# A change to a kernel

A Trainium2 kernel in raw Bass. Each change is traced through the code before it is run; then its result is given, and at the end why.

## The inputs

From the reference program:

~~~python
D_MODEL = 1024
BATCH = 1
SEQ = 1024
DEPTH = 2
CTX_LEN = 256
GRID_W = 64
N_MIXERS = 3
ROPE_BASE = 10000.0
EPS = 1e-6
BLOCK = 128
A_HEADS = 16
A_KV_HEADS = 4
A_GROUP = A_HEADS // A_KV_HEADS
A_HEAD_DIM = D_MODEL // A_HEADS
A_WIDTH = A_HEADS * A_HEAD_DIM
A_KV_WIDTH = A_KV_HEADS * A_HEAD_DIM
A_IN = 2 * A_WIDTH + 2 * A_KV_WIDTH
WINDOW = 128
B_HEADS = 16
B_NOPE = 64
B_ROPE = 32
B_V = 64
B_Q_LORA = D_MODEL // 2
B_KV_LORA = D_MODEL // 4
B_WIDTH = B_HEADS * B_V
B_IN = B_Q_LORA + B_KV_LORA + B_ROPE + B_WIDTH
C_INNER = 2 * D_MODEL
C_HEAD_DIM = 64
C_HEADS = C_INNER // C_HEAD_DIM
C_GROUPS = 4
C_HPG = C_HEADS // C_GROUPS
C_STATE = 128
C_CONV_K = 3
C_CHUNK = 128
C_CONV_DIM = C_INNER + 2 * C_GROUPS * C_STATE
C_IN = C_INNER + C_CONV_DIM + 2 * C_HEADS
DT_MIN = 1e-3
DT_MAX = 1e-1
F32 = jnp.float32
PLE_DIM = 256
RET_HEADS = 4
RET_HEAD_DIM = 128
SB_HEADS = 4
SB_HEAD_DIM = 128
RET_WIDTH = RET_HEADS * RET_HEAD_DIM
SB_WIDTH = SB_HEADS * SB_HEAD_DIM
def setup_inputs(seed=0):
    out = dict(first_inputs(seed))
    for name, value in second_inputs(seed + 1).items():
        if name != "x":
            out[name + "_2"] = value
    return out
def setup_inputs(seed=0):
    import zlib
    import numpy as np
    out = dict(_drawn_inputs(seed))
    spreads = {}
    factors = {'ctx': 3.677,
     'ada_b': 6.358,
     'norm_g': 8.0,
     'a_sink': 8.0,
     'b_q_norm': 8.0,
     'b_w_uq': 3.401,
     'b_kv_norm': 8.0,
     'rwkv_w1_2': 21.515,
     'rwkv_w2_2': 8.0,
     'rwkv_a0_2': 4.103,
     'rwkv_a1_2': 3.935,
     'rwkv_a2_2': 3.957,
     'rwkv_lnx_bias_2': 8.0}
    for name, (base, spread) in spreads.items():
        noise = np.random.default_rng([zlib.crc32(name.encode()), seed]).standard_normal(out[name].shape)
        drawn = base * np.exp(spread * noise) if base else spread * noise
        out[name] = __import__('jax').numpy.asarray(drawn.astype(out[name].dtype))
    for name, factor in factors.items():
        out[name] = (out[name] * factor).astype(out[name].dtype)
    return out
~~~

## The kernel

This version passes the check below. Parts that the changes do not touch are left out, as marked.

~~~python
import math
from contextlib import ExitStack, contextmanager
import numpy as np
import concourse.bass as bass
from concourse import mybir
from concourse.alu_op_type import AluOpType as ALU
F32 = mybir.dt.float32
ACT = mybir.ActivationFunctionType
AX = mybir.AxisListType
P = 128
D = 1024
KD = D // P
CTX_TILES, X_TILES = 2, 8
# ... lines 14 to 16 left out
A_HEADS, A_KV, A_DIM = 16, 4, 64
A_KEYS_X = 3 * P + CTX_TILES * P
A_PADDED = ALL_TILES + 2
B_HEADS, B_NOPE, B_ROPE, B_V = 16, 64, 32, 64
B_QK = B_NOPE + B_ROPE
B_QL, B_KVL = 512, 256
B_KEYS = ALL_TILES * P
R_HEADS, R_DIM = 4, 128
W_HEADS, W_DIM, W_CHUNK = 16, 64, 64
LORA = 64
# ... lines 27 to 92 left out
    def did(self, instruction, signal=None):
# ... lines 94 to 103 left out
class Weights:
    def __init__(self, nc, mem, name, sources, room=None):
# ... lines 106 to 108 left out
    def load(self, sp, names=None):
        for n in self.sources if names is None else names:
            shape, source = self.sources[n]
            sp.dma_start(self.at[n][:, :, :] if len(shape) == 3 else self.at[n][:, :, :, :], source).then_inc(self.arrived[n], 16)
class Columns:
# ... lines 114 to 116 left out
    def load(self, sp, i):
        sp.dma_start(self.at[i % 2], self.sources[i]).then_inc(self.arrived[i % 2], 16)
# ... lines 119 to 122 left out
class Ahead:
    def __init__(self, nc, mem, name, core, x, bank, gain, shift, rows, final=None):
        sem = lambda n: nc.alloc_semaphore(f"{name}_{n}")
        self.core, self.x, self.bank, self.gain, self.shift, self.final = core, x, bank, gain, shift, final
        self.squares, self.xn = rows
        self.stat = mem.enter_context(nc.sbuf_tensor(f"{name}_stat", [P, 2], F32))
        self.stat_steps, self.normed, self.xn_made, self.xT_made, self.steps, self.constants_in = (
            sem(n) for n in ("stat_steps", "normed", "xn_made", "xT_made", "steps", "constants_in"))
        self.norms = 1 if final is None else 2
    def act(self, act, x_made):
        one_table(act)
        act.wait_ge(*x_made)
        for n in range(self.norms):
            if n:
                act.wait_ge(self.normed, 1)
            act.activation(self.squares, self.x, ACT.Square, accum_out=self.stat[:, 0:1]).then_inc(self.stat_steps, 1)
            act.wait_ge(self.stat_steps, n * 3 + 1)
            act.activation(self.stat[:, 1:2], self.stat[:, 0:1], ACT.Ln, scale=1.0 / D, bias=self.core.eps[:, :]).then_inc(self.stat_steps, 1)
            act.wait_ge(self.stat_steps, n * 3 + 2)
            act.activation(self.stat[:, 1:2], self.stat[:, 1:2], ACT.Exp, scale=-0.5).then_inc(self.stat_steps, 1)
    def dve_scale(self, dve, constants):
        dve.wait_ge(self.constants_in, constants * 16)
        if self.final is not None:
            dve.wait_ge(self.stat_steps, 3)
            dve.scalar_tensor_tensor(self.x, self.x, self.stat[:, 1:2], self.final, ALU.mult, ALU.mult).then_inc(self.normed, 1)
            dve.wait_ge(self.normed, 1)
        dve.wait_ge(self.stat_steps, self.norms * 3)
        dve.tensor_scalar(self.xn, self.x, self.stat[:, 1:2], None, ALU.mult).then_inc(self.xn_made, 1)
    def pe_transpose(self, pe):
        pe.wait_ge(self.xn_made, 1)
        for k in range(KD):
            last = pe.transpose(self.bank[:, k * P:(k + 1) * P], self.xn[:, k * P:(k + 1) * P], self.core.ident)
        last.then_inc(self.xT_made, 1)
    def dve_columns(self, dve, read):
        dve.wait_ge(self.xT_made, 1)
        dve.wait_ge(*read)
        h = self.core.hT
        dve.tensor_tensor(h, self.bank.rearrange("p (k t) -> p k t", k=KD), fan(self.gain, P), ALU.mult).then_inc(self.steps, 1)
        if self.shift is not None:
            dve.wait_ge(self.steps, 1)
            dve.tensor_tensor(h, h, fan(self.shift, P), ALU.add).then_inc(self.steps, 1)
class Front:
    def __init__(self, nc, mem, name, core, gain, shift, psum, one_row=False, hT=None):
        self.gain, self.shift, self.psum = gain, shift, psum
        self.ident, self.eps = core.ident, core.eps
        self.per = 1 if shift is None else 2
        self.xn = mem.enter_context(nc.sbuf_tensor(f"{name}_xn", [P, D], F32))
        self.junk = self.xn if one_row else mem.enter_context(nc.sbuf_tensor(f"{name}_squares", [P, D], F32))
        self.hT = mem.enter_context(nc.sbuf_tensor(f"{name}_hT", [P, KD, P], F32)) if hT is None else hT
        self.stat = mem.enter_context(nc.sbuf_tensor(f"{name}_stat", [P, 2], F32))
        self.stat_steps = nc.alloc_semaphore(f"{name}_stat_steps")
        self.xn_made = nc.alloc_semaphore(f"{name}_xn_made")
        self.xT_made = nc.alloc_semaphore(f"{name}_xT_made")
        self.hT_made = nc.alloc_semaphore(f"{name}_hT_made")
    def act_stat(self, act, i, x):
        act.wait_ge(self.xn_made, i)
        act.activation(self.junk[:, :], x, ACT.Square, accum_out=self.stat[:, 0:1]).then_inc(self.stat_steps, 1)
        act.wait_ge(self.stat_steps, i * 3 + 1)
        act.activation(self.stat[:, 1:2], self.stat[:, 0:1], ACT.Ln, scale=1.0 / D, bias=self.eps[:, :]).then_inc(self.stat_steps, 1)
        act.wait_ge(self.stat_steps, i * 3 + 2)
        act.activation(self.stat[:, 1:2], self.stat[:, 1:2], ACT.Exp, scale=-0.5).then_inc(self.stat_steps, 1)
    def dve_scale(self, dve, i, x):
        dve.wait_ge(self.stat_steps, i * 3 + 3)
        dve.wait_ge(self.xT_made, i)
        dve.tensor_scalar(self.xn[:, :], x, self.stat[:, 1:2], None, ALU.mult).then_inc(self.xn_made, 1)
    def pe_transpose(self, pe, i):
        pe.wait_ge(self.xn_made, i + 1)
        pe.wait_ge(self.hT_made, i * self.per)
        for k in range(KD):
            last = pe.transpose(self.psum[:, k * P:(k + 1) * P], self.xn[:, k * P:(k + 1) * P], self.ident)
        last.then_inc(self.xT_made, 1)
    def dve_columns(self, dve, i, used=None):
        dve.wait_ge(self.xT_made, i + 1)
        if used is not None:
            dve.wait_ge(*used)
        xT = self.psum.rearrange("p (k t) -> p k t", k=KD)
        dve.tensor_tensor(self.hT[:, :, :], xT, fan(self.gain, P), ALU.mult).then_inc(self.hT_made, 1)
        if self.shift is None:
            return
        dve.wait_ge(self.hT_made, i * 2 + 1)
        dve.tensor_tensor(self.hT[:, :, :], self.hT[:, :, :], fan(self.shift, P), ALU.add).then_inc(self.hT_made, 1)
# ... lines 204 to 212 left out
class Core:
    def __init__(self, nc, mem):
# ... lines 215 to 222 left out
        self.hT = mem.enter_context(nc.sbuf_tensor("columns", [P, KD, P], F32))[:, :, :]
    def banks(self, first, n=1):
        return self.psum[:, first * BANK:(first + n) * BANK]
def columns_of(row):
    return row.rearrange("(k p) -> p k", p=P)
def weight_blocks(w):
    return w.rearrange("(k p) n -> p k n", p=P)
# ... lines 230 to 235 left out
        last = pe.matmul(bank[thin_rows(k % THIN), 0:n], left[:, :, k], right[:, k, :], start=(k < THIN), stop=(k + THIN >= KD))
    last.then_inc(done, 1)
def modulation(nc, core, a, hT, w_q, q_in, x_in):
    BLOCKS = 2 * D // BANK
    PER = BANK // P
    with ExitStack() as mem:
        sb = lambda name, shape: mem.enter_context(nc.sbuf_tensor(name, shape, F32))
        cond, sig = sb("cond", [P, 2, KD]), sb("cond_sigmoid", [P, 2, KD])
        bias, rows, norm = sb("ada_bias", [2, 2 * D]), sb("ada_rows", [P, 2 * D]), sb("ada_norm", [P, KD])
# ... lines 245 to 344 left out
class LaterModulation:
    WIDTH = 256
    PER = 256 // P
    CHUNKS = [(0, c) for c in range(8, 12)] + [(1, c) for c in range(12)]
    def __init__(self, nc, mem, core, a, rows_out):
        sb = lambda n, shape: mem.enter_context(nc.sbuf_tensor(f"later_{n}", shape, F32))
        sem = lambda n: nc.alloc_semaphore(f"later_{n}")
        self.core, self.a, self.rows_out = core, a, rows_out
        self.slots, self.bias = sb("slots", [P, 2, KD, self.WIDTH]), sb("bias", [2, 2, self.WIDTH])
        self.rows, self.sums, self.norm = sb("rows", [P, 2, self.WIDTH]), sb("sums", [2, 2, self.WIDTH]), sb("norm", [P, KD])
        self.slot_in = [sem(f"slot_in{k}") for k in range(2)]
        self.norm_in, self.zeroed, self.used, self.rows_made, self.turned, self.sums_made, self.modulated = (
            sem(n) for n in ("norm_in", "zeroed", "used", "rows_made", "turned", "sums_made", "modulated"))
# ... lines 358 to 363 left out
    def sp_load(self, sp, n):
        if n >= len(self.CHUNKS):
            return
        layer, c = self.CHUNKS[n]
# ... lines 368 to 374 left out
    def sp_store(self, sp, n):
        if n not in self.gates:
            return
        layer, c = self.CHUNKS[n]
# ... lines 379 to 392 left out
        rows = self.rows[:, n % 2, :]
# ... lines 394 to 418 left out
    def dve_columns(self, dve):
        core, part = self.core, 2 * KD
        dve.wait_ge(self.norm_in, 16)
        dve.wait_ge(self.turned, self.CHUNKS.index((1, 7)) + 1)
        by_cond = lambda n: self.col_bank[:, n * part:(n + 1) * part].rearrange("p (k n) -> p n k", n=2)
        dve.scalar_tensor_tensor(core.gain[:, 1, :, :], by_cond(1), 1.0, self.norm[:, :].unsqueeze(1).broadcast_to([P, 2, KD]), ALU.add,
                                 ALU.mult).then_inc(self.modulated, 1)
        dve.tensor_copy(core.shift[:, 1, :, :], by_cond(0)).then_inc(self.modulated, 1)
# ... lines 427 to 437 left out
def window_qkv(nc, core, a, qT, kT, v, w_q, q_in, x_in, hT, hT_dram, mask, mask_in, sink_rows, sink_in):
    name = "wq"
    NT, H, KV = ALL_TILES, A_HEADS, A_KV * A_DIM
    with ExitStack() as mem:
        sb = lambda n, shape: mem.enter_context(nc.sbuf_tensor(f"{name}_{n}", shape, F32))
# ... lines 443 to 591 left out
def window_attend(nc, core, a, qT, kT, v, o, mask, mask_in, sink_rows, sink_in, prefetch):
    name = "wa"
    SCALE = A_DIM ** -0.5
    H, PAIRS = A_HEADS, WINDOW_PAIRS
    blocks_of = lambda t: ([t] if t < CTX_TILES else ([t - 1] if t > CTX_TILES else []) + [t])
    key_tiles = lambda t: [0, 1] if t < CTX_TILES else blocks_of(t) + [0, 1] + ([t + 1] if t + 1 < ALL_TILES else [])
    U = ALL_TILES * PAIRS
    tile, pair = lambda u: u // PAIRS, lambda u: u % PAIRS
    tiles = lambda u: key_tiles(tile(u))
    with ExitStack() as mem:
        sb = lambda n, shape: mem.enter_context(nc.sbuf_tensor(f"{name}_{n}", shape, F32))
# ... lines 603 to 607 left out
        (sink_made, s_made, s_read, neg_made, p_made, pT_made, pT_moved, fifth_made, fifth_moved, pv_made, oT_moved,
         over_steps, over_made, back_read) = (nc.alloc_semaphore(f"{name}_{n}") for n in (
# ... lines 610 to 774 left out
def gate_and_project(nc, core, name, o, o_from, tiles, weights, late, columns, gate_rows, next_tile, next_gain, next_shift, following, later=None, final=None):
    with ExitStack() as mem:
        sb = lambda n, shape: mem.enter_context(nc.sbuf_tensor(f"{name}_{n}", shape, F32))
# ... lines 778 to 782 left out
        gate_in, g_made, silu_made, og_made, ogT_made, ogT_read, y_made, y_steps = (
            nc.alloc_semaphore(f"{name}_{n}") for n in (
# ... lines 785 to 792 left out
        if final is not None:
            final_gain, norm_columns = sb("final_gain", [P, D]), sb("norm_columns", [P, KD])
            next_gain = norm_columns[:, :]
        ahead = Ahead(nc, mem, f"{name}_next", core, core.x[:, next_tile, :], core.banks(0, 2), next_gain, next_shift, scratch,
# ... lines 797 to 800 left out
        CHUNKS = 0 if later is None else len(later.CHUNKS)
# ... lines 802 to 955 left out
def latent_projections(nc, core, a, q_dram, qr_dram, k_dram, kr_dram, v_dram, hT, hT_dram, w_cq, w_cq_in, pair0, pair0_in):
    name = "lp"
    H, PAIRS = B_HEADS, B_HEADS // 2
    QB, VB = B_QL // P, B_KVL // P
    LATENTS, GROUP, QUADS = B_QL + B_KVL + B_ROPE, 4, B_HEADS * B_ROPE // P
    TILES = [CTX_TILES + t for t in range(X_TILES)] + list(range(CTX_TILES))
    STEPS = len(TILES)
# ... lines 963 to 986 left out
    with ExitStack() as mem:
        sb = lambda n, shape: mem.enter_context(nc.sbuf_tensor(f"{name}_{n}", shape, F32))
# ... lines 989 to 1008 left out
        with nc.Block() as block:
            @block.sync
            def _(sp):
# ... lines 1012 to 1024 left out
                def moved(r):
# ... lines 1026 to 1327 left out
def latent_attention(nc, core, q_dram, qr_dram, k_dram, kr_dram, v_dram, o, pair0, prefetch):
    name = "la"
    H, K, QT = B_HEADS, B_KEYS, X_TILES
    KT = K // P
    SCALE = B_QK ** -0.5
    GROUPS_OF_PAIR, PAIRS = QT // 2, H // 2
    G, FILLS, BLOCKS = PAIRS * (QT // 2), 4 * KT // 4, 4
    CHUNKS = [slice(c, min(c + BANK, K)) for c in range(0, K, BANK)]
# ... lines 1336 to 1338 left out
    with ExitStack() as mem:
        sb = lambda n, shape: mem.enter_context(nc.sbuf_tensor(f"{name}_{n}", shape, F32))
# ... lines 1341 to 1348 left out
        kr_in, s_made, top_made, neg_made, p_made, pT_made, o_made, oT_moved, back_made, inverse_made, back_read = (
            nc.alloc_semaphore(f"{name}_{n}") for n in (
# ... lines 1351 to 1359 left out
        with nc.Block() as block:
            @block.sync
            def _(sp):
                values_of = v_dram.rearrange("(t p) n -> p t n", p=P)
                def load(p):
                    slot = p % 2
                    done = pair_in[slot]
                    both = lambda t: t[2 * p:2 * p + 2].rearrange("h d t -> (h d) t")
                    sp.dma_start(qT[:, slot, :], both(q_dram)).then_inc(done, 16)
                    sp.dma_start(kT[:, slot, :], both(k_dram)).then_inc(done, 16)
                    for h in range(2):
                        for i in range(2):
                            rows = slice(unit(h, i) * B_ROPE, (unit(h, i) + 1) * B_ROPE)
                            sp.dma_start(qr[rows, slot, :], qr_dram[2 * p + h]).then_inc(done, 16)
                    sp.dma_start(v[:, slot, :, :], values_of[:, :, 2 * p * B_V:(2 * p + 2) * B_V]).then_inc(done, 16)
# ... lines 1375 to 1463 left out
            def _(pe):
# ... lines 1465 to 1508 left out
                for g in range(-1, G + 1):
                    ahead, here, behind = g + 1 < G, 0 <= g < G, g >= 1
# ... lines 1511 to 1541 left out
def retention(nc, core, a, weights, next_weights, o, hT_dram):
    name = "ret"
    H, W = R_HEADS, R_HEADS * R_DIM
    cd = [float(np.exp(np.float32(P) * np.log(np.float32(1.0 - 2.0 ** (-5.0 - h))))) for h in range(H)]
    with ExitStack() as mem:
        sb = lambda n, shape: mem.enter_context(nc.sbuf_tensor(f"{name}_{n}", shape, F32))
# ... lines 1548 to 1552 left out
        norm_columns, gn_gain, gn_eps = sb("norm_columns", [P, KD]), sb("gn_gain", [P, W]), sb("gn_eps", [P, 1])
# ... lines 1554 to 1557 left out
        front = Front(nc, mem, name, core, norm_columns[:, :], None, core.banks(0, 2), hT=core.hT)
# ... lines 1559 to 1734 left out
def stick_projections(nc, core, a, weights, hT_dram, o, qT, kT, v):
    name = "sp"
    H, W = R_HEADS, R_HEADS * R_DIM
    LAST, CHUNK = X_TILES - 1, X_TILES // 2
    order = [LAST] + list(range(LAST))
    with ExitStack() as mem:
        hT = mem.enter_context(nc.sbuf_tensor(f"{name}_hT", [P, KD, CHUNK * P], F32))
        w_v, w_g, w_q, w_k = (weights.at[f"w{n}"] for n in range(4))
        hT_in = [nc.alloc_semaphore(f"{name}_hT_in{t}") for t in range(CHUNK)]
        zv_made, zg_made, v_moved, g_moved, turned_made, turned_moved = (
            nc.alloc_semaphore(f"{name}_{n}") for n in ("zv_made", "zg_made", "v_moved", "g_moved", "turned_made", "turned_moved"))
# ... lines 1746 to 1748 left out
        with nc.Block() as block:
            @block.sync
            def _(sp):
                def load(t):
                    sp.dma_start(hT[:, :, columns(t)], hT_dram[t]).then_inc(hT_in[t % CHUNK], 16)
# ... lines 1754 to 1760 left out
            def _(act):
                for n, t in enumerate(order):
# ... lines 1763 to 1765 left out
                    act.activation(o[:, t, W:], g_banks[n % 2], ACT.Silu).then_inc(g_moved, 1)
            @block.vector
            def _(dve):
                for n, (c, h, which) in enumerate(turns):
                    if n == len(turns) // 2:
                        dve.wait_ge(zg_made, order.index(CHUNK - 1) + 1)
                        dve.tensor_copy(hT[:, :, columns(LAST)], core.hT).then_inc(hT_in[LAST % CHUNK], 16)
# ... lines 1773 to 1810 left out
def stick_breaking(nc, core, a, o, qT, kT, v, room, prefetch):
    name = "sk"
    H, N = R_HEADS, X_TILES * P
    SCALE = R_DIM ** -0.5
    CHUNK, ROWS = BANK // P, 3
# ... lines 1816 to 1819 left out
    with ExitStack() as mem:
        sb = lambda n, shape: mem.enter_context(nc.sbuf_tensor(f"{name}_{n}", shape, F32))
# ... lines 1822 to 1824 left out
        (mask_in, z_made, soft_steps, relu_made, summed, arg_made, w_made, turned, moved, pv_done, o_read) = (
            nc.alloc_semaphore(f"{name}_{n}") for n in (
# ... lines 1827 to 1835 left out
        with nc.Block() as block:
# ... lines 1837 to 1841 left out
            def _(act):
                one_table(act)
                def softplus_part(u):
# ... lines 1845 to 1851 left out
                    act.activation(soft_of(u), soft_of(u), ACT.Ln, bias=1.0).then_inc(soft_steps, 1)
# ... lines 1853 to 1855 left out
                def move(u):
                    for n, blocks in enumerate(chunks_of(u)):
# ... lines 1858 to 1861 left out
                        act.activation(wT[:, g % 2, 0:len(blocks) * P], turn_bank(g)[:, 0:len(blocks) * P], ACT.Copy).then_inc(moved, 1)
# ... lines 1863 to 1872 left out
            def _(dve):
# ... lines 1874 to 1878 left out
                def sum_behind(u):
                    dve.wait_ge(soft_steps, (u + 1) * SOFT)
                    dve.wait_ge(relu_made, u + 1)
                    dve.tensor_tensor_scan(row_of(u)[:, ::-1], soft_of(u)[:, ::-1], row_of(u)[:, ::-1], 0.0, ALU.add, ALU.add).then_inc(summed, 1)
# ... lines 1883 to 1899 left out
            def _(pe):
# ... lines 1901 to 1910 left out
                def turn(u):
                    pe.wait_ge(w_made, u + 1)
                    for n, blocks in enumerate(chunks_of(u)):
                        g = first_chunk[u] + n
                        if g >= 2:
                            pe.wait_ge(moved, g - 1)
# ... lines 1917 to 1919 left out
                def outputs(u):
# ... lines 1921 to 1923 left out
                    for n, blocks in enumerate(chunks_of(u)):
                        g = first_chunk[u] + n
                        pe.wait_ge(moved, g + 1)
                        for m, t in enumerate(blocks):
# ... lines 1928 to 1932 left out
                for u in range(len(units)):
                    if u + 2 <= LAST:
                        scores(u + 2)
                    turn(u)
# ... lines 1937 to 1943 stand in the diff
        sb = lambda n, shape: mem.enter_context(nc.sbuf_tensor(f"{name}_{n}", shape, F32))
        wo0, wo1, wg0, wg1, wp = (weights.at[n] for n in ("wo0", "wo1", "wg0", "wg1", "wp"))
        p_rows, pT_all, pT = sb("p_rows", [P, X_TILES, PD * P]), sb("pT_all", [P, X_TILES, PD * P]), sb("pT", [P, PD, P])
        oT, xT, sig, add = sb("oT", [P, KD, P]), sb("xT", [P, KD, P]), sb("sig", [P, D]), sb("add", [P, D])
        o_row, x_row = sb("o_row", [P, D]), sb("x_row", [P, D])
        (p_in, o_first_in, o_rest_in, o_copied, x_copied, oT_made, oT_moved, y_made, x_summed, xT_made, xT_moved, g_made, sig_made,
         p_transposed, p_moved, pT_copied, pp_made, steps_sem) = (
            nc.alloc_semaphore(f"{name}_{n}") for n in (
                "p_in", "o_first_in", "o_rest_in", "o_copied", "x_copied", "oT_made", "oT_moved", "y_made", "x_summed", "xT_made", "xT_moved",
                "g_made", "sig_made", "p_transposed", "p_moved", "pT_copied", "pp_made", "steps"))
        x = lambda i: core.x[:, i + CTX_TILES, :]
        oT_banks, y_banks, xT_banks, g_banks = (core.banks(n, 2) for n in (0, 2, 4, 6))
        pp_banks = core.banks(4, 2)
# ... lines 1957 to 1962 stand in the diff
            @block.sync
            def _(sp):
                if rows is not None:
                    row_tiles = rows.rearrange("(t p) d -> p t d", p=P)
                    sp.dma_start(o[:, 0:2, :], row_tiles[:, 0:2, :]).then_inc(o_first_in, 16)
                    weights.load(sp, ("wo0", "wo1"))
                sp.dma_start(p_rows[:, :, :], a["p_2"][layer, 0].rearrange("(t p) d -> p t d", p=P)).then_inc(p_in, 16)
# ... lines 1970 to 1975 stand in the diff
                if final is not None:
                    sp.dma_start(gain[:, :], final[0].partition_broadcast(P)).then_inc(gain_in, 16)
                    with sp.Fori(0, X_TILES) as i:
                        hold(sp, normed, i + 1)
                        sp.dma_start(final[1][bass.ds(i * P, P), :], x(i)).then_inc(stored, 16)
                    sp.wait_ge(stored, X_TILES * 16)
            @block.scalar
            def _(act):
                def copy_o(i):
                    act.wait_ge(oT_made, i)
                    act.activation(o_row[:, :], o[:, i, :], ACT.Copy).then_inc(o_copied, 1)
                def move_oT(i):
                    act.wait_ge(oT_made, i + 1)
                    act.wait_ge(y_made, i)
                    act.activation(oT[:, :, :], blocks(oT_banks), ACT.Copy).then_inc(oT_moved, 1)
                def gate(i):
# ... lines 1992 to 1994 left out
                    act.wait_ge(steps_sem, i * STEPS)
# ... lines 1996 to 2004 left out
                def norm(i):
                    act.wait_ge(steps_sem, (i + 1) * STEPS)
# ... lines 2007 to 2009 left out
                    act.activation(stat[:, 1:2], stat[:, 0:1], ACT.Ln, scale=1.0 / D, bias=core.eps[:, :]).then_inc(stat_steps, 1)
# ... lines 2011 to 2031 left out
                if rows is not None:
                    act.wait_ge(o_rest_in, 16)
                tile(0, False)
# ... lines 2035 to 2040 stand in the diff
                copy_x(X_TILES - 1)
                move_xT(X_TILES - 1)
                if final is not None:
                    norm(X_TILES - 2)
                gate(X_TILES - 1)
                if final is not None:
                    norm(X_TILES - 1)
            @block.vector
            def _(dve):
                def residual(i):
                    dve.wait_ge(y_made, i + 1)
                    dve.tensor_tensor(x(i), x(i), y_banks, ALU.add).then_inc(x_summed, 1)
                def gate(i):
                    steps = Steps(dve, steps_sem, STEPS, i)
                    dve.wait_ge(sig_made, i + 1)
                    dve.wait_ge(pp_made, i + 1)
                    steps.did(dve.tensor_tensor(add[:, :], sig[:, :], pp_banks, ALU.mult))
                    steps.settle()
                    steps.did(dve.tensor_tensor(x(i), x(i), add[:, :], ALU.add))
# ... lines 2060 to 2070 left out
                if final is not None:
                    dve.wait_ge(gain_in, 16)
                tile(0, False)
                with dve.Fori(1, X_TILES - 2) as i:
# ... lines 2075 to 2081 stand in the diff
                if final is not None:
                    norm(X_TILES - 1)
            @block.tensor
            def _(pe):
                def transpose_o(i):
                    pe.wait_ge(o_copied, i + 1)
                    pe.wait_ge(oT_moved, i)
                    for k in range(KD):
                        last = pe.transpose(oT_banks[:, k * P:(k + 1) * P], o_row[:, k * P:(k + 1) * P], core.ident)
                    last.then_inc(oT_made, 1)
                def output(i):
                    pe.wait_ge(oT_moved, i + 1)
                    pe.wait_ge(x_summed, i)
                    product(pe, y_banks[:, 0:BANK], oT[:, :, :], wo0[:, :, :])
                    product(pe, y_banks[:, BANK:], oT[:, :, :], wo1[:, :, :], y_made)
                def transpose_x(i):
                    pe.wait_ge(x_copied, i + 1)
                    pe.wait_ge(steps_sem, i * STEPS)
# ... lines 2100 to 2111 left out
                pe.wait_ge(oT_moved, 1)
# ... lines 2113 to 2128 left out
                pe.wait_ge(weights.arrived["wp"], 16)
                with pe.Fori(0, X_TILES - 2) as i:
                    transpose_o(i + 2)
                    gate(i)
# ... lines 2133 to 2138 stand in the diff
    name = "rp"
    STREAMS = 6
    LO = LORA
    R, K, V, G, W, A = range(STREAMS)
    ORDER = (W, A, K, R, V, G)
    OUTPUTS = (K, A, R, W, V, G)
    with ExitStack() as mem:
        sb = lambda n, shape: mem.enter_context(nc.sbuf_tensor(f"{name}_{n}", shape, F32))
        w_last = sb("w_last", [P, 2, KD, D])
        w = {n: [first.at[f"{part}{half}"][:, :, :] for half in range(2)] for n, part in ((K, "k"), (R, "r"))}
        w.update({n: [w_last[:, s, :, half * BANK:(half + 1) * BANK] for half in range(2)] for s, n in enumerate((V, G))})
        w_down, w_up, hidden = sb("w_down", [P, 2, KD, LO]), sb("w_up", [LO + 1, 2, D]), sb("hidden", [LO + 1, 2, P])
# ... lines 2151 to 2162 stand in the diff
        DIFF = 3
# ... lines 2164 to 2176 stand in the diff
                with sp.Fori(0, X_TILES) as i:
                    for m, n in enumerate(OUTPUTS):
                        hold(sp, moved, i * STREAMS + (m + 1))
                        sp.dma_start(raw[n][bass.ds(i * P, P), :], rows[:, m % 2, :]).then_inc(stored[m % 2], 16)
                for parity in range(2):
# ... lines 2182 to 2188 stand in the diff
                    act.activation(hidden[0:LO, 0, :], down_banks[0], ACT.Tanh).then_inc(down_moved, 1)
                    act.wait_ge(down_made, i * 2 + 2)
                    act.activation(hidden[0:LO, 1, :], down_banks[1], ACT.Copy).then_inc(down_moved, 1)
                    for m, n in enumerate(OUTPUTS):
                        act.wait_ge(out_made, i * STREAMS + (m + 1))
                        act.wait_ge(stored[m % 2], (i * (STREAMS // 2) + m // 2) * 16)
# ... lines 2195 to 2201 stand in the diff
            @block.vector
            def _(dve):
                dve.memset(last[:, :, :], 0.0)
# ... lines 2205 to 2213 stand in the diff
                    steps.did(dve.tensor_copy(last[:, :, :], hT[:, :, P - 1:P]))
                    steps.end()
                    dve.wait_ge(diff_steps, (i + 1) * DIFF)
                def mix(i, j):
# ... lines 2218 to 2224 stand in the diff
                    for j in (2, 3):
                        dve.wait_ge(down_made, i * 2 + (j - 1))
                        mix(i, j)
# ... lines 2228 to 2260 stand in the diff
                        mm.then_inc(down_made, 1)
                    else:
                        m = OUTPUTS.index(n)
                        if n in w_in:
                            pe.wait_ge(w_in[n], 16)
                        else:
                            for half in range(2):
                                pe.wait_ge(first.arrived[f"{'k' if n == K else 'r'}{half}"], 16)
                        pe.wait_ge(moved, i * STREAMS + max(m - 1, 0))
                        product(pe, out_banks[m % 2][:, 0:BANK], mixed[:, j % 2, :, :], w[n][0])
# ... lines 2271 to 2276 stand in the diff
                        mm = pe.matmul(out_banks[m % 2][:, c:c + BANK], hidden[:, q, :], w_up[:, q, c:c + BANK], start=True, stop=True)
                    mm.then_inc(out_made, 1)
                def tile(i, ahead):
                    first_product(i, 0)
                    first_product(i, 1)
                    first_product(i, 2)
                    second_product(i, A)
                    first_product(i, 3)
# ... lines 2285 to 2291 stand in the diff
                tile(X_TILES - 1, False)
def rwkv_scan(nc, core, a, raw, y_dram):
    name = "rs"
    NT, H, N, PAIRS, CHUNKS = X_TILES, W_HEADS, W_DIM, W_HEADS // 2, P // W_CHUNK
    C = W_CHUNK
    LEVELS, GROUPS, GH = 5, 4, W_HEADS // 4
    QUADS, ITEMS = W_HEADS // 4, 8
    UNITS = LEVELS * GROUPS
    with ExitStack() as mem:
        sb = lambda n, shape: mem.enter_context(nc.sbuf_tensor(f"{name}_{n}", shape, F32))
# ... lines 2302 to 2309 left out
        A = sb("A", [P, 3, H, 2, C])
        inv, Z = sb("inverse", [P, 2, H, C]), sb("Z", [P, H, C])
        T, TT = inv[:, 0, :, :], inv[:, 1, :, :]
        U, G, HmT, S = sb("U", [P, H, N]), sb("G", [P, H, N]), sb("HmT", [P, CHUNKS, PAIRS, C]), sb("S", [P, PAIRS, N])
# ... lines 2314 to 2326 left out
        q = {n: nc.alloc_semaphore(f"{name}_{n}") for n in SIGNALS}
        kb_in, v_in = ([nc.alloc_semaphore(f"{name}_{n}{s}") for s in range(2)] for n in ("kb_in", "v_in"))
# ... lines 2329 to 2333 left out
        def keys(eng, i):
# ... lines 2335 to 2345 left out
            eng.tensor_tensor(k[s][:, :], k[s][:, :], t1[:, :], ALU.add).then_inc(q["key_steps"], 1)
# ... lines 2347 to 2368 left out
        with nc.Block() as block:
# ... lines 2370 to 2419 left out
            def _(pool):
# ... lines 2421 to 2423 left out
                def start_output(i):
# ... lines 2425 to 2430 left out
                    tt(y, y, lnx_b[:, :], ALU.add).then_inc(q["y_started"], 1)
                def finish_output(i):
# ... lines 2433 to 2438 left out
                    tt(y, y, dev[:, :], ALU.add).then_inc(q["y_steps"], 1)
# ... lines 2440 to 2546 left out
            def _(dve):
# ... lines 2548 to 2595 left out
                def join(i, m):
                    dve.wait_ge(q["join_made"], i * UNITS + (m + 1))
                    first = 0 if m < UNITS - GROUPS else 1
# ... lines 2599 to 2664 left out
            def _(pe):
# ... lines 2666 to 2812 left out
                for i in range(NT):
                    inverse(i)
                    weigh(i)
                    ahead = i + 1 < NT
# ... lines 2817 to 2836 left out
def program(nc, a, out):
    with ExitStack() as mem:
        core = Core(nc, mem)
        rows = nc.dram_tensor("modulation_rows", [2, 2, 3 * D], F32, kind="Internal").ap()
# ... lines 2841 to 2845 left out
        room = rooms.enter_context(nc.sbuf_tensor("first_weights", [P, KD, BANK], F32))
        both = ExitStack()
        mem.enter_context(both)
        hT = [core.hT, both.enter_context(nc.sbuf_tensor("other_columns", [P, KD, P], F32))[:, :, :]]
        cq_in = nc.alloc_semaphore("latent_w_cq_in")
        with ExitStack() as layer:
# ... lines 2852 to 2855 left out
            first = Weights(nc, layer, "window_first", {"wg0": halves("wg", a["a_w_in"][0][:, D + 2 * A_KV * A_DIM:])["wg0"]}, room={"wg0": room})
            q_in = [nc.alloc_semaphore(f"window_q_in{half}") for half in range(2)]
            x_in = [nc.alloc_semaphore(f"x_in{part}") for part in range(2)]
            with stage(nc):
                modulation(nc, core, a, hT, o[:, 0:KD, :], q_in, x_in)
            with ExitStack() as keys:
# ... lines 2862 to 2866 left out
                mask_in, sink_in = nc.alloc_semaphore("window_mask_in"), nc.alloc_semaphore("window_sink_in")
# ... lines 2868 to 2871 left out
            with ExitStack() as held:
# ... lines 2873 to 2875 left out
                def following(sp):
                    sp.dma_start(room[:, :, :], weight_blocks(a["b_w_in"][0])[:, :, 0:B_QL]).then_inc(cq_in, 16)
# ... lines 2878 to 2890 left out
        pair0_in = nc.alloc_semaphore("latent_pair0_in")
# ... lines 2892 to 2896 left out
        with ExitStack() as layer:
            o = layer.enter_context(nc.sbuf_tensor("latent_o", [P, X_TILES, D], F32))
            gate_halves = halves("wg", a["b_w_in"][0][:, B_LATENTS:])
            first = Weights(nc, layer, "latent_first", {"wg0": gate_halves["wg0"]}, room={"wg0": room})
# ... lines 2901 to 2914 left out
        weights, room = even, even.at
        with ExitStack() as layer:
            o = layer.enter_context(nc.sbuf_tensor("even_o", [P, X_TILES, D], F32))
            with ExitStack() as held:
                stick_weights = Weights(nc, held, "stick", {
                    f"w{n}": ([P, KD, width], even_w[:, :, (4 + part) * width:(5 + part) * width]) for n, part in enumerate((2, 3, 0, 1))}, room=weights.at)
# ... lines 2921 to 2923 left out
                output_sources = lambda layer, w_out: {**halves("wo", w_out), **halves("wg", a["ple_gate_2"][layer]),
                                                       "wp": ([P, 2, D], weight_blocks(a["ple_proj_2"][layer]))}
                rooms_of = lambda names: {n: room[f"w{m}"] for n, m in names.items()}
                weights = Weights(nc, held, "output0", output_sources(0, a["even_w_out_2"][0]), room=rooms_of({"wo0": 2, "wo1": 3, "wg0": 0, "wg1": 1}))
                first = Weights(nc, held, "rwkv_first", {**halves("r", a["odd_w_in_2"][0, 0]), **halves("k", a["odd_w_in_2"][0, 1])},
                                room=rooms_of({"k0": 2, "k1": 3, "r0": 0, "r1": 1}))
                with ExitStack() as heads:
                    qT, kT = (heads.enter_context(nc.sbuf_tensor(n, [P, R_HEADS, X_TILES * P], F32)) for n in ("stick_qT", "stick_kT"))
                    v = heads.enter_context(nc.sbuf_tensor("stick_v", [P, X_TILES, R_HEADS * R_DIM], F32))
                    with stage(nc):
                        stick_projections(nc, core, a, stick_weights, even_hT, o, qT, kT, v)
                    with stage(nc):
                        stick_breaking(nc, core, a, o, qT, kT, v, [room[f"w{n}"] for n in range(2)], lambda sp: weights.load(sp, ("wo0", "wo1")))
# ... lines 2937 to 2943 stand in the diff
            rwkv_projections(nc, core, a, raw, first)
        rooms.close()
        with stage(nc):
            rwkv_scan(nc, core, a, raw, y)
        with ExitStack() as layer:
            o = layer.enter_context(nc.sbuf_tensor("odd_o", [P, X_TILES, D], F32))
            weights = Weights(nc, layer, "output1", output_sources(1, a["odd_w_out_2"][0]))
            with stage(nc):
                project_and_gate(nc, core, a, "pg1", 1, o, weights, rows=y, final=(a["final_gain_2"], out))
_INS = ["x", "c", "ctx", "c_ctx", "ada_w", "ada_b", "norm_g", "final_g", "a_w_in", "a_sink", "a_w_out", "b_w_in", "b_q_norm",
        "b_w_uq", "b_kv_norm", "b_w_ukv", "b_w_out", "p_2", "norm_gain_2", "final_gain_2", "ple_proj_2", "ple_gate_2",
        "even_w_in_2", "even_w_out_2", "ret_gn_gain_2", "odd_mu_2", "odd_w_in_2", "odd_w_out_2", "rwkv_w0_2", "rwkv_w1_2",
        "rwkv_w2_2", "rwkv_a0_2", "rwkv_a1_2", "rwkv_a2_2", "rwkv_k_k_2", "rwkv_k_a_2", "rwkv_r_k_2", "rwkv_lnx_gain_2",
# ... lines 2957 to 2973 left out
~~~

## The check

Each version is built for the chip and then run in the instruction-level simulator with its race detector on. The run must end, and the outputs must be finite and agree with the reference within bounds. A version can fail by a data race, a semaphore race, a deadlock, NaN or inf, wrong values, a read of memory that it has not written, or a refusal by the build. The simulator fills memory that was never written with NaN and refuses most reads of bytes that still belong to an earlier tile.

## Change 1, to the kernel above

~~~diff
--- before.py
+++ after.py
@@ -1937,7 +1937,7 @@
                     if u:
                         outputs(u - 1)
                 outputs(LAST)
-def project_and_gate(nc, core, a, name, layer, o, weights, rows=None, final=None, following=None):
+def project_and_gate(nc, core, a, name, layer, o, weights, rows=None, final=None, following=None, next_norm=None):
     PD = 2
     PB = BANK // (PD * P)
     with ExitStack() as mem:
@@ -1957,6 +1957,9 @@
         if final is not None:
             gain, stat, squares = sb("gain", [P, D]), sb("stat", [P, 2]), sb("squares", [P, D])
             gain_in, stat_steps, normed, stored = (nc.alloc_semaphore(f"{name}_{n}") for n in ("gain_in", "stat_steps", "normed", "stored"))
+        if next_norm is not None:
+            norm_columns = sb("norm_columns", [P, KD])
+            ahead = Ahead(nc, mem, f"{name}_next", core, x(0), core.banks(0, 2), norm_columns[:, :], None, [o_row[:, :], o_row[:, :]])
         blocks = lambda t, n=KD: t.rearrange("p (k t) -> p k t", k=n)
         STEPS = 2
         with nc.Block() as block:
@@ -1970,6 +1973,8 @@
                 weights.load(sp, ("wg0", "wg1", "wp"))
                 if rows is not None:
                     sp.dma_start(o[:, 2:, :], row_tiles[:, 2:, :]).then_inc(o_rest_in, 16)
+                if next_norm is not None:
+                    sp.dma_start(norm_columns[:, :], columns_of(next_norm), allow_slow_non_contiguous=True).then_inc(ahead.constants_in, 16)
                 if following is not None:
                     sp.wait_ge(y_made, X_TILES)
                     following(sp)
@@ -2035,6 +2040,9 @@
                 with act.Fori(1, X_TILES - 2) as i:
                     tile(i, final is not None)
                 move_xT(X_TILES - 2)
+                if next_norm is not None:
+                    act.wait_ge(oT_made, X_TILES)
+                    ahead.act(act, (steps_sem, STEPS))
                 if final is not None:
                     norm(X_TILES - 3)
                 gate(X_TILES - 2)
@@ -2075,7 +2083,11 @@
                     tile(i, final is not None)
                 if final is not None:
                     norm(X_TILES - 3)
+                if next_norm is not None:
+                    ahead.dve_scale(dve, 1)
                 gate(X_TILES - 2)
+                if next_norm is not None:
+                    ahead.dve_columns(dve, (y_made, X_TILES))
                 if final is not None:
                     norm(X_TILES - 2)
                 gate(X_TILES - 1)
@@ -2133,6 +2145,9 @@
                     output(i + 2)
                     transpose_x(i + 1)
                 gate(X_TILES - 2)
+                if next_norm is not None:
+                    pe.wait_ge(oT_moved, X_TILES)
+                    ahead.pe_transpose(pe)
                 transpose_x(X_TILES - 1)
                 gate(X_TILES - 1)
 def rwkv_projections(nc, core, a, raw, first):
@@ -2151,12 +2166,13 @@
         norm_columns, mu = sb("norm_columns", [P, KD]), sb("mu", [P, STREAMS, KD])
         last, diff, mixed = sb("last", [P, KD, 1]), sb("diff", [P, KD, P]), sb("mixed", [P, 2, KD, P])
         rows = core.x[:, 0:CTX_TILES, :]
-        front = Front(nc, mem, name, core, norm_columns[:, :], None, core.banks(0, 2), one_row=True)
-        small_in, mu_in, lora_in, mix_made, diff_steps, mul_made, down_made, down_moved, out_made, moved, stored_even, stored_odd, ones_made = (
+        front = Front(nc, mem, name, core, norm_columns[:, :], None, core.banks(0, 2), one_row=True, hT=core.hT)
+        small_in, mu_first_in, mu_in, up_in, mix_made, diff_steps, mul_made, down_made, down_moved, out_made, moved, stored_even, stored_odd, ones_made = (
             nc.alloc_semaphore(f"{name}_{n}") for n in (
-                "small_in", "mu_in", "lora_in", "mix_made", "diff_steps", "mul_made", "down_made", "down_moved", "out_made", "moved",
+                "small_in", "mu_first_in", "mu_in", "up_in", "mix_made", "diff_steps", "mul_made", "down_made", "down_moved", "out_made", "moved",
                 "stored_even", "stored_odd", "ones_made"))
         w_in = {n: nc.alloc_semaphore(f"{name}_w_in{n}") for n in (V, G)}
+        down_in = [nc.alloc_semaphore(f"{name}_down_in{n}") for n in range(2)]
         stored = (stored_even, stored_odd)
         x = lambda i: core.x[:, i + CTX_TILES, :]
         out_banks, down_banks = [core.banks(2, 2), core.banks(4, 2)], [core.banks(6)[0:LO, 0:P], core.banks(7)[0:LO, 0:P]]
@@ -2164,13 +2180,15 @@
         with nc.Block() as block:
             @block.sync
             def _(sp):
+                sp.dma_start(mu[:, W, :], columns_of(a["odd_mu_2"][0, W]), allow_slow_non_contiguous=True).then_inc(mu_first_in, 16)
+                for n, down in enumerate(("rwkv_w1_2", "rwkv_a1_2")):
+                    sp.dma_start(w_down[:, n, :, :], weight_blocks(a[down][0])).then_inc(down_in[n], 16)
+                    for stream in ((A, K), (R, V, G))[n]:
+                        sp.dma_start(mu[:, stream, :], columns_of(a["odd_mu_2"][0, stream]), allow_slow_non_contiguous=True).then_inc(mu_in, 16)
+                for n, (up, bias) in enumerate((("rwkv_w2_2", "rwkv_w0_2"), ("rwkv_a2_2", "rwkv_a0_2"))):
+                    sp.dma_start(w_up[0:LO, n, :], a[up][0]).then_inc(up_in, 16)
+                    sp.dma_start(w_up[LO:LO + 1, n, :], a[bias][0].unsqueeze(0)).then_inc(up_in, 16)
                 sp.dma_start(norm_columns[:, :], columns_of(a["norm_gain_2"][1]), allow_slow_non_contiguous=True).then_inc(small_in, 16)
-                for n in range(STREAMS):
-                    sp.dma_start(mu[:, n, :], columns_of(a["odd_mu_2"][0, n]), allow_slow_non_contiguous=True).then_inc(mu_in, 16)
-                for n, (down, up, bias) in enumerate((("rwkv_w1_2", "rwkv_w2_2", "rwkv_w0_2"), ("rwkv_a1_2", "rwkv_a2_2", "rwkv_a0_2"))):
-                    sp.dma_start(w_down[:, n, :, :], weight_blocks(a[down][0])).then_inc(lora_in, 16)
-                    sp.dma_start(w_up[0:LO, n, :], a[up][0]).then_inc(lora_in, 16)
-                    sp.dma_start(w_up[LO:LO + 1, n, :], a[bias][0].unsqueeze(0)).then_inc(lora_in, 16)
                 first.load(sp, ("r0", "r1"))
                 for s, n in enumerate((V, G)):
                     sp.dma_start(w_last[:, s, :, :], weight_blocks(a["odd_w_in_2"][0, n])).then_inc(w_in[n], 16)
@@ -2182,7 +2200,6 @@
                     sp.wait_ge(stored[parity], X_TILES * STREAMS // 2 * 16)
             @block.scalar
             def _(act):
-                front.act_stat(act, 0, x(0))
                 def tile(i, ahead):
                     act.wait_ge(down_made, i * 2 + 1)
                     act.wait_ge(out_made, i * STREAMS)
@@ -2195,7 +2212,7 @@
                         act.activation(rows[:, m % 2, :], out_banks[m % 2],
                                        {G: ACT.Silu, W: ACT.Sigmoid, A: ACT.Sigmoid}.get(n, ACT.Copy)).then_inc(moved, 1)
                         if n == R and ahead:
-                            front.act_stat(act, i + 1, x(i + 1))
+                            front.act_stat(act, i, x(i + 1))
                 with act.Fori(0, X_TILES - 1) as i:
                     tile(i, True)
                 tile(X_TILES - 1, False)
@@ -2205,9 +2222,9 @@
                 dve.memset(hidden[LO:LO + 1, :, :], 1.0).then_inc(ones_made, 1)
                 def difference(i):
                     steps = Steps(dve, diff_steps, DIFF, i)
-                    dve.wait_ge(front.hT_made, i + 1)
+                    dve.wait_ge(front.hT_made, i)
                     dve.wait_ge(mix_made, i * STREAMS)
-                    hT = front.hT
+                    hT = core.hT
                     steps.did(dve.tensor_tensor(diff[:, :, 0:1], last[:, :, :], hT[:, :, 0:1], ALU.subtract))
                     steps.did(dve.tensor_tensor(diff[:, :, 1:P], hT[:, :, 0:P - 1], hT[:, :, 1:P], ALU.subtract))
                     steps.settle()
@@ -2218,7 +2235,7 @@
                     out = mixed[:, j % 2, :, :]
                     dve.tensor_tensor(out, diff[:, :, :], fan(mu[:, ORDER[j], :], P), ALU.mult).then_inc(mul_made, 1)
                     dve.wait_ge(mul_made, i * STREAMS + (j + 1))
-                    dve.tensor_tensor(out, out, front.hT[:, :, :], ALU.add).then_inc(mix_made, 1)
+                    dve.tensor_tensor(out, out, core.hT, ALU.add).then_inc(mix_made, 1)
                 def tile(i, ahead):
                     dve.wait_ge(out_made, i * STREAMS)
                     mix(i, 1)
@@ -2228,33 +2245,31 @@
                     dve.wait_ge(out_made, i * STREAMS + 1)
                     mix(i, 4)
                     if ahead:
-                        front.dve_scale(dve, i + 1, x(i + 1))
+                        front.dve_scale(dve, i, x(i + 1))
                     dve.wait_ge(out_made, i * STREAMS + 3)
                     mix(i, 5)
                     if ahead:
-                        front.dve_columns(dve, i + 1, used=(mix_made, (i + 1) * STREAMS))
+                        front.dve_columns(dve, i, used=(mix_made, (i + 1) * STREAMS))
                         difference(i + 1)
                         dve.wait_ge(out_made, i * STREAMS + 5)
                         mix(i + 1, 0)
-                front.dve_scale(dve, 0, x(0))
+                difference(0)
+                dve.wait_ge(mu_first_in, 16)
+                mix(0, 0)
+                dve.wait_ge(mu_in, (STREAMS - 1) * 16)
                 dve.wait_ge(small_in, 16)
-                front.dve_columns(dve, 0)
-                difference(0)
-                dve.wait_ge(mu_in, STREAMS * 16)
-                mix(0, 0)
                 with dve.Fori(0, X_TILES - 1) as i:
                     tile(i, True)
                 tile(X_TILES - 1, False)
             @block.tensor
             def _(pe):
-                front.pe_transpose(pe, 0)
-                pe.wait_ge(lora_in, 6 * 16)
                 pe.wait_ge(ones_made, 1)
                 def first_product(i, j):
                     pe.wait_ge(mix_made, i * STREAMS + (j + 1))
                     n = ORDER[j]
                     if n in (W, A):
                         m = (W, A).index(n)
+                        pe.wait_ge(down_in[m], 16)
                         pe.wait_ge(down_moved, i * 2)
                         for k in range(KD):
                             mm = pe.matmul(down_banks[m], w_down[:, m, k, :], mixed[:, j % 2, k, :], start=(k == 0), stop=(k == KD - 1))
@@ -2271,6 +2286,7 @@
                         product(pe, out_banks[m % 2][:, BANK:], mixed[:, j % 2, :, :], w[n][1], out_made)
                 def second_product(i, n):
                     q, m = (W, A).index(n), OUTPUTS.index(n)
+                    pe.wait_ge(up_in, 4 * 16)
                     pe.wait_ge(down_moved, i * 2 + q + 1)
                     pe.wait_ge(moved, i * STREAMS + max(m - 1, 0))
                     for c in range(0, D, BANK):
@@ -2285,7 +2301,7 @@
                     second_product(i, W)
                     first_product(i, 4)
                     if ahead:
-                        front.pe_transpose(pe, i + 1)
+                        front.pe_transpose(pe, i)
                     first_product(i, 5)
                 with pe.Fori(0, X_TILES - 1) as i:
                     tile(i, True)
@@ -2937,7 +2953,7 @@
             with ExitStack() as held:
                 weights.at["wp"] = held.enter_context(nc.sbuf_tensor("output0_wp", [P, 2, D], F32))
                 with stage(nc):
-                    project_and_gate(nc, core, a, "pg0", 0, o, weights, following=lambda sp: first.load(sp, ("k0", "k1")))
+                    project_and_gate(nc, core, a, "pg0", 0, o, weights, following=lambda sp: first.load(sp, ("k0", "k1")), next_norm=a["norm_gain_2"][1])
         raw = nc.dram_tensor("rwkv_raw", [6, X_TILES * P, D], F32, kind="Internal").ap()
         y = nc.dram_tensor("rwkv_y", [X_TILES * P, D], F32, kind="Internal").ap()
         with stage(nc):
~~~

### Trace

1. The hunks, in order.
 - `project_and_gate` gains `next_norm`. It allocates `norm_columns` (32 B per partition) and an `Ahead` on `x(0)`, banks 0 and 1, with both rows in `o_row`.
 - Its sync queue loads `norm_columns` on `constants_in`.
 - Its scalar queue adds a wait for `oT_made` 8, then `ahead.act`, before `gate(6)`.
 - Its vector queue adds `dve_scale` before `gate(6)` and `dve_columns` after it, writing `core.hT`.
 - Its tensor queue adds a wait for `oT_moved` 8 and eight transposes after `gate(6)`.
 - `rwkv_projections` puts `front.hT` on `core.hT`, and has new semaphores `mu_first_in`, `up_in` and `down_in[2]` in place of `lora_in`.
 - Its loads are reordered.
 - Tile 0's `act_stat`, `dve_scale`, `dve_columns` and `pe_transpose` go away, and every later front index drops by one.
 - `difference(0)` becomes the first vector work after the two memsets.
 - The call passes `norm_gain_2[1]`.

2. Is `x(0)` final when `ahead.act` reads it? `gate(0)` makes two steps, `add` and then `x(i) + add`. The scalar engine waits `steps_sem >= 2`, so both have completed, and no later residual or gate writes tile 0.

3. Is `o_row` free? The reader of each copy is `transpose_o`, whose last transpose increments `oT_made`. Eight tiles give 8, and `act.wait_ge(oT_made, X_TILES)` asks for 8. `Square` then writes `o_row`, and Ln and Exp follow, each behind its own `stat_steps` wait. The vector engine waits for 3 before it writes `xn` over the same bytes. Every write of `o_row` is ordered.

4. Banks 0 and 1: `move_oT(7)` reads them last and makes `oT_moved` 8. The tensor queue waits for 8, then for `xn_made` 1, and only then transposes. `dve_columns` waits `xT_made` 1. `output` writes banks 2 and 3, gating uses 4 to 7, so no two engines meet in a bank here. The source is in SBUF and the product goes to SBUF, with one PSUM input on the vector engine, which is legal.

5. Can the new waits form a cycle? Scalar needs `oT_made` 8, made in tensor's loop trip i=5. Vector's `dve_scale` needs scalar's three statistics, issued before scalar's `gate(6)`. Tensor's `gate(6)` comes before its new transposes and does not need vector's `gate(6)` to finish. Vector's `gate(6)` needs `sig_made` 7 and `pp_made` 7, both ahead of the new transposes. `dve_columns` then needs `xT_made` 1 and `y_made` 8, and `output(7)` sits in trip 5. No cycle appears in the printed lines. The bodies of the scalar `tile` are left out.

6. `core.hT` crosses from one stage to the next. It is allocated in `Core`, its writer is `pg0`'s `dve_columns`, and nothing printed in `pg0` reads it. The values are tile 0 normalised with `norm_gain_2[1]`, the same as the removed prologue computed. `stage(nc)` separates the two blocks; its body is left out.

7. Shifted front counts. Trip i=0: `act_stat(0, x(1))` waits `xn_made >= 0`, and reaches `stat_steps` 3; `dve_scale(0)` waits 3 and makes `xn_made` 1; `pe_transpose(0)` waits 1 and `hT_made >= 0`; `dve_columns(0)` waits `xT_made` 1 and `mix_made` 6, making `hT_made` 1; `difference(1)` waits 1. Trip i=3: `stat_steps` 12, `xn_made` 4, `hT_made` 4, `difference(4)` waits 4. Last trip i=6: `hT_made` 7, `difference(7)` waits 7. The counts are consistent. `Square` overwrites `xn` only after `out_made` i*6+3, products issued by the tensor queue after the previous tile's transposes, so the shared row holds.

8. The loads. `mu_first_in` covers stream W, and `mix(0, 0)` uses `ORDER[0]`, which is W. `mu_in` receives A, K, R, V, G: five times 16 is 80, equal to `(STREAMS - 1) * 16`. `up_in` receives four loads, and the wait is for 64. Each `down_in` gets one load and one wait of 16 before its product. The gain columns are behind `small_in` before the loop. Each wait is for a full total, so no partial count can satisfy it.

9. The removed vector prologue carried waits: `stat_steps` 3, then `xT_made` 1, then `hT_made` 1. What did they order besides the front? The vector queue starts with `dve.memset(last[:, :, :], 0.0)`, with no increment, and `dve.memset(hidden[LO:LO + 1, :, :], 1.0).then_inc(ones_made, 1)`. Before the change, `dve_scale(0)` was issued after both, its completion made `xn_made` 1, the tensor engine waited on that, and vector waited on the resulting `xT_made` 1. VectorE is strict FIFO, so this chain came back only after the memset of `last` was complete.

10. After the change, `difference(0)` waits `hT_made >= 0` and `mix_made >= 0`, both true at once. Its first instruction is `tensor_tensor(diff[:, :, 0:1], last[:, :, :], hT[:, :, 0:1], ALU.subtract)`, which reads `last`. Does any wait cover the memset? `ones_made` is waited on only by the tensor queue. `steps.settle()` comes after this read. The constructor of `Steps` is left out, but it is given `diff_steps`, which the memset never increments. Nothing closes the pair.

11. Is a same-engine pair enough? The Trainium skill's VectorE page says the DRAIN between two vector operations does not make a same-engine read-after-write safe, and that a semaphore is the way to order it. It also says one intervening DVE operation removed the stale read in measurement; the memset of `hidden` stands between, so silicon might give zeros. That is an observation about timing, not an ordering by semaphore. The kernel itself waits before each such dependence, as in `dve.wait_ge(mul_made, ...)` and `dve.wait_ge(self.steps, 1)`, which suggests the detector asks for it.

12. Two other same-engine pairs in the new start: `mix(0, 0)` reads `diff` after `dve.wait_ge(diff_steps, 3)`, and its second half waits `mul_made` 1. Those are closed.

13. Weighing: the handoff in `pg0`, the shifted counts and the split loads hold. The one open pair is the memset of `last` against the first read in `difference(0)`, unordered on every schedule once the prologue waits are gone. The numbers would probably be right, so the likely first failure is the race detector's report on `last`. The doubt left is whether the detector counts the in-order vector queue as ordering.

Verdict before the run: it fails with a data race (chance of passing: 17 in 100).

### Result

The version failed with a data race.

~~~text
RaceCondition: Single-core race (core 0)
READ(rp_last) without proper synchronization with prior op WRITE(rp_last) which is DVE instruction #2182, but this READ is only synchronized with DVE instructions through #2181.
Prior Instruction I-20069 : DVE Memset out=[dt.float32@rp_last_set:[[8, 128], [1, 8]]] mode=Const constant=0 
Current Instruction I-20073 : DVE TensorTensor wait:S[rp_mix_made]>=0 out=[dt.float32@rp_diff_set:[[1024, 128], [128, 8]]] in=[dt.float32@rp_last_set:[[8, 128], [1, 8]], dt.float32@columns_set:[[1024, 128], [128, 8]]] op=AluOpType.subtract  update:S[rp_diff_steps]++1
~~~

## Trying a fix

Step 10 found this fault. The message's write #2182 is the uncounted memset of `last`; its read is the first subtract of `difference(0)`, whose `mix_made >= 0` orders nothing. The vector queue must wait for `ones_made`, incremented by the memset behind it, before that read.

~~~diff
--- before.py
+++ after.py
@@ -2254,4 +2254,5 @@
                         dve.wait_ge(out_made, i * STREAMS + 5)
                         mix(i + 1, 0)
+                dve.wait_ge(ones_made, 1)
                 difference(0)
                 dve.wait_ge(mu_first_in, 16)
~~~

The memset of `hidden` follows that of `last` in VectorE's strict FIFO, so `ones_made` 1 should cover both, as the removed prologue's chain did through `xn_made`. The semaphore gets one increment and both waits ask for 1, so no cycle or partial count arises. No space is added. A later fault hidden by this stop is the main doubt, since tile 0's handoff in `columns` and the shifted front counts are only now reached in full. Chance of passing: 88 in 100.

The patched version passed the check.

The run confirms that one wait for `ones_made` 1 is enough for the check; the patched version was not run on a chip. It cures the fault with a real ordering: the first subtract waits for the memset of `hidden` and so for the one before it. "must wait for `ones_made`" is too strong: an increment on the memset of `last` itself, with its own wait, would also serve. The rest of the change stays.

## Why change 1 failed

The rule that decides the case comes from the first message and the passing run: the issue order of VectorE does not order a write before a read, but a wait on an increment of a later compute instruction in that in-order queue covers the earlier compute instructions too. Before the change, the prologue's chain through `xn_made` and `xT_made` did this.

Only the checker objects, by the Trainium skill's VectorE page. The memset of `hidden` starts at partition 64, the other two outputs at partition 0, so by its model of held instructions that memset and the subtract behind it each start only after all earlier vector work has finished; it also measured that one intervening operation removes the stale read. On a chip: not run.

The trace in hindsight. The verdict before the run was right, and by the real cause. Steps 9 and 10 decided it and hold: the removed waits were listed, then the first read of `last` was found with both of its waits at 0. Step 6 rested on the left-out body of `stage(nc)`, step 5 on left-out `tile` bodies, and step 10 on the left-out `Steps`. Step 11 inferred the detector's demand from the kernel's habits; the message settles that doubt, since two vector instructions with one between them were refused. The patched version keeps the handoff through `core.hT`, the shifted counts and the split loads, and the check raised nothing against them. No second fault showed.

To carry over. When a change removes a prologue whose waits came back to the same engine, list each earlier write on that engine, above all one that has no increment, such as a memset, and find the wait that now covers its first reader.
